# A change to a kernel

A Trainium2 kernel in Tile. Each change is traced through the code before it is run; then its result is given, and at the end why.

## The inputs

From the reference program:

~~~python
D_MODEL = 1024
BATCH = 1
SEQ = 1024
DEPTH = 1
GRID_W = 64
CTX_LEN = 256
D_MIX = D_MODEL
HEAD_DIM = 64
RW_W = D_MIX // 4
RW_H = RW_W // HEAD_DIM
RW_DH = HEAD_DIM
RW_LW = 64
RW_LA = 64
RW_LG = 128
NA_W = D_MIX // 2
NA_H = NA_W // HEAD_DIM
NA_KR = 8
NA_KC = 16
SC_W = D_MIX - RW_W - NA_W
SC_K = 3
PEER_H = 8
PEER_NKEYS = 128
PEER_N = PEER_NKEYS * PEER_NKEYS
PEER_DQ = 256
PEER_TOPK = 16
PEER_CHUNK = 128
NORM_EPS = 1e-6
GN_EPS = 64e-5
NEG_INF = -1e30
IN_SPLITS = (RW_W, RW_W, RW_W, 2 * RW_LW, 2 * RW_LA, RW_LG, NA_W, NA_W, NA_W, SC_W, SC_W, SC_W)
D_IN = sum(IN_SPLITS)
kernel_name = 'hybrid_rwkv7_natten_shortconv_peer_dit'
_drawn_inputs = setup_inputs
def setup_inputs(seed: int = 0) -> dict:
    key = jax.random.key(seed)
    keys = iter(jax.random.split(key, 32))
    nrm = lambda shape, std: std * jax.random.normal(next(keys), shape, jnp.float32)
    L, D = DEPTH, D_MODEL
    return {
        'x': nrm((BATCH, SEQ, D), 1.0),
        'c': nrm((BATCH, D), 1.0),
        'ctx': nrm((BATCH, CTX_LEN, D), 1.0),
        'c_ctx': nrm((D,), 1.0),
        'ada_w': nrm((L, D, 6 * D), 0.5 * D ** -0.5),
        'ada_b': nrm((L, 6 * D), 0.02),
        'norm1_g': 1.0 + nrm((L, D), 0.02),
        'norm2_g': 1.0 + nrm((L, D), 0.02),
        'w_in': nrm((L, D, D_IN), D ** -0.5),
        'rw_w0': jnp.linspace(-5.0, 1.0, RW_W, dtype=jnp.float32) + nrm((L, 2, RW_W), 0.1),
        'rw_w_up': nrm((L, 2, RW_LW, RW_W), 0.5 * RW_LW ** -0.5),
        'rw_a0': nrm((L, 2, RW_W), 0.1),
        'rw_a_up': nrm((L, 2, RW_LA, RW_W), 0.5 * RW_LA ** -0.5),
        'rw_g_up': nrm((L, RW_LG, RW_W), RW_LG ** -0.5),
        'rw_k_k': 0.85 + nrm((L, RW_W), 0.05),
        'rw_k_a': 1.0 + nrm((L, RW_W), 0.05),
        'rw_r_k': nrm((L, RW_H, RW_DH), 0.1),
        'rw_lnx_g': 1.0 + nrm((L, RW_W), 0.02),
        'na_rpb': nrm((L, NA_H, 2 * NA_KR - 1, 2 * NA_KC - 1), 0.1),
        'sc_conv_w': nrm((L, SC_K, SC_W), SC_K ** -0.5),
        'w_out': nrm((L, D_MIX, D), D_MIX ** -0.5),
        'peer_q_w': nrm((L, D, PEER_H * PEER_DQ), D ** -0.5),
        'peer_sub_keys': nrm((L, PEER_H, 2, PEER_NKEYS, PEER_DQ // 2), (PEER_DQ // 2) ** -0.5),
        'peer_u': nrm((L, PEER_N, D), D ** -0.5),
        'peer_v': nrm((L, PEER_N, D), PEER_TOPK ** -0.5),
        'final_g': 1.0 + nrm((D,), 0.02),
    }
def setup_inputs(seed=0):
    import zlib
    import numpy as np
    out = dict(_drawn_inputs(seed))
    spreads = {}
    factors = {'ctx': 2.719,
     'ada_b': 2.822,
     'norm1_g': 6.633,
     'norm2_g': 64.0,
     'rw_w_up': 64.0,
     'rw_a0': 64.0,
     'rw_a_up': 14.946,
     'rw_k_k': 64.0,
     'rw_k_a': 64.0,
     'rw_lnx_g': 64.0,
     'na_rpb': 64.0,
     'final_g': 7.633,
     'c_ctx': 3.387,
     'rw_w0': 8.0,
     'peer_q_w': 3.221,
     'peer_sub_keys': 3.247,
     'peer_u': 3.934,
     'peer_v': 3.206}
    for name, (base, spread) in spreads.items():
        noise = np.random.default_rng([zlib.crc32(name.encode()), seed]).standard_normal(out[name].shape)
        drawn = base * np.exp(spread * noise) if base else spread * noise
        out[name] = jnp.asarray(drawn.astype(out[name].dtype))
    for name, factor in factors.items():
        out[name] = (out[name] * factor).astype(out[name].dtype)
    return out
~~~

## The kernel

This version passes the check below. Parts that the changes do not touch are left out, as marked.

~~~python
import itertools
from contextlib import ExitStack
import numpy as np
import concourse.bass as bass
import concourse.tile as tile
from concourse import mybir
from concourse._compat import with_exitstack
F32 = mybir.dt.float32
F32R = mybir.dt.float32r
BF16 = mybir.dt.bfloat16
I32 = mybir.dt.int32
U32 = mybir.dt.uint32
AF = mybir.ActivationFunctionType
OP = mybir.AluOpType
AX = mybir.AxisListType
P = 128
D = 1024
KD = D // P
TC = 256
TL = 1024
T = TC + TL
TBLK = ((0, 256), (256, 512), (768, 512))
LBLK = ((256, 512), (768, 512))
NCH = T // 64
# ... lines 25 to 27 left out
NCST = 13
GTILES = (0, 6, 7)
DTILES = (1, 2, 3, 4, 5)
SORTED = (0, 1, 2, 3, 6, 4, 5, 7)
GT, NG = len(GTILES), len(GTILES) * P
TD = len(DTILES) * P
GROUPS = ((0, 256), (256, 512), (768, 256))
DBLK = ((0, 256), (256, 384))
EB, VB = 4, 7
PACE = dict(b1=(80, 60), g1=(50, 30), u=340)
REST = (14, 4)
@with_exitstack
def hybrid_kernel(ctx: ExitStack, tc: tile.TileContext, A: dict, out: bass.AP, dbg=None):
    nc = tc.nc
    dbg = dbg or {}
    def tap(name, ap):
        if name in dbg:
            nc.sync.dma_start(dbg[name], ap)
    def pool(name, bufs=1, side="left"):
        return tc.tile_pool(name=name, bufs=bufs, side=side, reuse_waits="tile")
    def ppool(name):
        return tc.tile_pool(name=name, bufs=1, space=bass.MemoryType.PSUM, reuse_waits="tile")
    const = ctx.enter_context(pool("const"))
    dram = ctx.enter_context(tc.tile_pool(name="dram", bufs=1, space=bass.MemoryType.DRAM))
    def cload(name, shape, src):
        t = const.tile(shape, F32, tag=name, name=name)
        nc.sync.dma_start(t, src)
        return t
    d_k = dram.tile([P, 2, T], F32, name="d_k")
    d_kk = dram.tile([P, 2, T], F32, name="d_kk")
    d_r = dram.tile([P, 2, TL], F32, name="d_r")
    d_lw = dram.tile([P, T], F32, name="d_lw")
    d_la = dram.tile([P, T], F32, name="d_la")
    d_gt = dram.tile([P, 2, TL], F32, name="d_gt")
    d_v = dram.tile([T, 256], F32, name="d_v")
    d_q = dram.tile([P, 4, TL], F32, name="d_q")
    d_kn = dram.tile([P, 4, T], F32, name="d_kn")
    d_vn = dram.tile([T, 512], F32, name="d_vn")
    d_y = dram.tile([P, KD, TL], F32, name="d_y")
    d_ys = dram.tile([P, 2, 16, 64], F32, name="d_ys")
    d_x1 = dram.tile([TL, D], F32, name="d_x1")
    d_h2 = dram.tile([NG, D], F32, name="d_h2")
    d_ht = dram.tile([P, KD, P], F32, name="d_ht")
    d_u = dram.tile([P, 2, TL], F32, name="d_u")
    d_zb = dram.tile([P, 2, TL], F32, name="d_zb")
    d_h = dram.tile([P, KD, T], F32, name="d_h")
    d_ge = dram.tile([P * P, TD], F32, name="d_ge")
    d_g = dram.tile([P * P, TD], F32, name="d_g")
    st_w = ExitStack()
    W = [st_w.enter_context(pool("wst", 2, "right"))]
    WT = [W[0], ("w", "wh", "wl"), 2]
    st_n = ExitStack()
    sq = st_n.enter_context(pool("sq", 2, "right"))
    cc = cload("cc", [P, KD, 2], A["cc"])
    crl = W[0].tile([P, D], F32, name="crl", bufs=1)
    crc = sq.tile([P, D], F32, name="crc", bufs=1)
# ... lines 84 to 90 left out
    for t0, n in TBLK:
        xts.append(sq.tile([P, KD, n], F32, name=f"xt{t0}", bufs=1))
    nc.sync.dma_start(xts[0], A["xT"][:, :, 0:TC])
    modT = const.tile([P, 48, 2], F32, name="modT")
    epst = {}
    def eps_tile(v):
        if v not in epst:
            epst[v] = const.tile([P, 1], F32, name=f"eps{len(epst)}")
            nc.vector.memset(epst[v], v)
        return epst[v]
    for v_ in (1e-6, 1e-12, 64e-5):
        eps_tile(v_)
    def rsqrt(pl, dst, ms, n, eps, scale, tag, get=None):
        get = get or (lambda nm: pl.tile([P, n], F32, tag=nm, name=nm, bufs=1))
        y, t = get(tag + "y")[:, :n], get(tag + "t")[:, :n]
        nc.scalar.activation(y, ms, AF.Ln, bias=eps_tile(eps), scale=scale)
        nc.scalar.activation(y, y, AF.Exp, scale=-0.5)
        nc.scalar.activation(t, y, AF.Square)
        nc.vector.scalar_tensor_tensor(t, ms, eps / scale, t, op0=OP.add, op1=OP.mult)
        nc.vector.scalar_tensor_tensor(t, t, -0.5 * scale, y, op0=OP.mult, op1=OP.mult)
        nc.vector.scalar_tensor_tensor(dst, y, 1.5, t, op0=OP.mult, op1=OP.add)
    def mm3(ps, lt, rt, start, stop):
        (lh_, ll_), (rh_, rl_) = lt, rt
        nc.tensor.matmul(ps, lh_, rh_, start=start, stop=False)
        nc.tensor.matmul(ps, lh_, rl_, start=False, stop=False)
        nc.tensor.matmul(ps, ll_, rh_, start=False, stop=stop)
    scc = const.tile([P, KD, 2], F32, name="scc")
    nc.scalar.activation(scc, cc, AF.Tanh, scale=0.5)
    nc.vector.tensor_scalar(scc, scc, 0.5, 0.5, op0=OP.mult, op1=OP.add)
    nc.vector.tensor_mul(scc, scc, cc)
    st_p = ExitStack()
    pw1 = st_p.enter_context(ppool("pw1"))
    NBANK = {"ra": 3, "rb": 2, "ch": 1, "pj": 2}
    def drain(gen):
        for _ in gen:
            pass
    def bank(name, tag):
        return pw1.tile([P, 512], F32, tag=tag, name=name, bufs=NBANK[tag])
    HB = {}
    NWB = 2
    def new_h(blk, i):
        for nm in ("hbh", "hbl"):
            HB[nm] = [W[0].tile([P, 512], F32R, tag=f"{nm}{k}", name=f"{nm}{k}_{blk[0]}{i}", bufs=1) for k in range(KD)]
    def split_h(k, x_, n):
        h1 = HB["hbh"][k][:, :n]
        nc.scalar.copy(h1, x_)
        nc.gpsimd.tensor_tensor(HB["hbl"][k][:, :n], x_, h1.bitcast(F32), op=OP.subtract)
    def load_h(t0, n, i):
        new_h((t0, n), i)
        for k2 in range(KD // 2):
            hf = WT[0].tile([P, 2, 512], F32, tag=WT[1][0], name=f"hf{k2}_{t0}{i}", bufs=NWB)[:, :, :n]
            nc.sync.dma_start(hf, d_h[:, 2 * k2:2 * k2 + 2, t0:t0 + n])
            for j in range(2):
                split_h(2 * k2 + j, hf[:, j, :], n)
    def load_w(m):
        w = WT[0].tile([P, KD, P], F32, tag=WT[1][0], name=f"w{m}", bufs=NWB)
        nc.sync.dma_start(w, A["w_in"][:, m])
        return w
    def split_w(w, name):
        wh = WT[0].tile([P, KD, P], F32R, tag=WT[1][1], name=f"wh{name}", bufs=WT[2])
        nc.scalar.copy(wh, w)
        wl = WT[0].tile([P, KD, P], F32R, tag=WT[1][2], name=f"wl{name}", bufs=WT[2])
        nc.gpsimd.tensor_tensor(wl, w, wh.bitcast(F32), op=OP.subtract)
        return wh, wl
    def sumsq(b):
        n = TBLK[b][1]
        ps = bank(f"ss{b}", "pj")[:, :n]
        for k in range(KD):
            x2 = sq.tile([P, 512], F32, tag="x2", name=f"x2_{b}{k}", bufs=3)[:, :n]
            nc.scalar.activation(x2, xts[b][:, k, :], AF.Square)
            nc.tensor.matmul(ps, ones, x2, start=k == 0, stop=k == KD - 1)
        return ps
    def silu_rows(c_, t):
        nc.scalar.activation(t, c_, AF.Tanh, scale=0.5)
        nc.vector.tensor_scalar(t, t, 0.5, 0.5, op0=OP.mult, op1=OP.add)
        nc.vector.tensor_mul(c_, c_, t)
        return c_
    def ada_rows(pl, m, scbs, bufs):
        w = pl.tile([P, 2, D], F32, tag="awT", name=f"awT{m}", bufs=bufs)
        i = m if m < 8 else m - 8
        nc.sync.dma_start(w, A["ada_wT"][i:i + 2].rearrange("a p d -> p a d"))
        for a in range(2):
            for j, scb in enumerate(scbs):
                o_ = pl.tile([P, D], F32, tag="awo", name=f"awo{m}{a}{j}", bufs=2) if j + 1 < len(scbs) else w[:, a, :]
                nc.vector.tensor_tensor_reduce(o_, w[:, a, :], scb, 1.0, 0.0, OP.mult, OP.add, modT[:, m + a, j:j + 1])
    ss = [sumsq(0)]
    scbs = [silu_rows(c_, sq.tile([P, D], F32, tag="awo", name=f"ct{j}", bufs=2)) for j, c_ in enumerate((crl, crc))]
    for m in range(8, 16, 2):
        w = sq.tile([P, 2, KD, P], F32, tag="aw", name=f"aw{m}", bufs=4)
        nc.sync.dma_start(w, A["ada_w"][:, m - 8:m - 6])
        ps = bank(f"ada{m}", "ra")
        for j in range(2):
            for k in range(KD):
# ... lines 184 to 189 left out
    sc1 = const.tile([P, KD, 2], F32, name="sc1")
    nc.vector.scalar_tensor_tensor(sc1, modT[:, 8:16, :], 1.0,
                                   n1g.unsqueeze(2).to_broadcast([P, KD, 2]), op0=OP.add, op1=OP.mult)
    def normed(b):
        (t0, n), j, x_ = TBLK[b], int(b == 0), xts[b]
        r_ = sq.tile([P, n], F32, name=f"rst{b}", bufs=1)
        rsqrt(sq, r_, ss[b], n, 1e-6, 1.0 / D, f"rn{n}")
        for k in range(KD):
            nc.vector.tensor_mul(x_[:, k, :], x_[:, k, :], r_)
            nc.scalar.activation(x_[:, k, :], x_[:, k, :], AF.Identity, bias=modT[:, k, j:j + 1], scale=sc1[:, k, j:j + 1])
            if b == 0:
                split_h(k, x_[:, k, :], n)
        nc.sync.dma_start(d_h[:, :, t0:t0 + n], x_)
# ... lines 203 to 205 left out
    for b in (1, 2):
        nc.sync.dma_start(xts[b], A["xT"][:, :, TBLK[b][0]:TBLK[b][0] + 512])
        ss.append(sumsq(b))
    n2g = cload("n2g", [P, KD], A["norm2_g"])
    w0t = cload("w0t", [P, 4], A["rw_w0"])
# ... lines 211 to 219 left out
    tap("hT", d_h)
    st_n.close()
    def proj(m, blk, evac):
        wh, wl = split_w(wpre.pop(0) if wpre else load_w(m), m)
        t0, n = blk
        ps = bank(f"pj{m}_{t0}", "pj")
        for k in range(KD):
            mm3(ps[:, :n], (wh[:, k, :], wl[:, k, :]), (HB["hbh"][k][:, :n], HB["hbl"][k][:, :n]), k == 0, k == KD - 1)
        return evac(ps[:, :n], t0, n)
    def stg(name):
        return W[0].tile([P, 512], F32, tag="stg", name=name, bufs=4)
    def spill(dst, off=0, func=None, scale=1.0):
        def f(ps, t0, n):
            s = stg(f"sg{t0}")[:, :n]
            if func is None and scale == 1.0:
                ev = nc.scalar.copy(s, ps)
            else:
                ev = nc.scalar.activation(s, ps, func or AF.Copy, scale=scale)
            nc.scalar.dma_start(dst[:, t0 - off:t0 - off + n], s)
            return ev
        return f
    def spill_tok(dst, c0):
        def f(ps, t0, n):
            s = stg(f"st{t0}")[:, :n]
            nc.scalar.copy(s, ps)
            pt = bank(f"ptk{c0}{t0}", "pj")
            for j in range(n // P):
                nc.tensor.transpose(pt[:, j * P:(j + 1) * P], s[:, j * P:(j + 1) * P], ident)
            s2 = stg(f"st2{t0}")[:, :n]
            ev = nc.scalar.copy(s2, pt[:, :n])
            nc.scalar.dma_start(dst[t0:t0 + n, c0:c0 + P].rearrange("(j p) c -> p j c", p=P),
                                s2.rearrange("p (j c) -> p j c", c=P))
            return ev
        return f
    def kev(h):
        def f(ps, t0, n):
            s = stg(f"ks{h}{t0}")[:, :n]
            nc.scalar.copy(s, ps)
            nc.scalar.dma_start(d_k[:, h, t0:t0 + n], s)
            s2 = stg(f"k2{h}{t0}")[:, :n]
            nc.scalar.activation(s2, s, AF.Square, scale=kkt[:, h:h + 1])
            pn = bank(f"kn{h}{t0}", "pj")
            nc.tensor.matmul(pn[:, :n], onbd, s2, start=True, stop=True)
            rs = stg(f"kr{h}{t0}")[:, :n]
            rsqrt(W[0], rs, pn[:, :n], n, 1e-12, 1.0, f"kn{n}", stg)
            nc.vector.scalar_tensor_tensor(rs, s, kkt[:, h:h + 1], rs, op0=OP.mult, op1=OP.mult)
            nc.sync.dma_start(d_kk[:, h, t0:t0 + n], rs)
        return f
    def gev(ps, t0, n):
        s = stg(f"sg{t0}")
        nc.scalar.activation(s, ps, AF.Tanh, scale=0.5)
        nc.vector.tensor_scalar(s, s, 0.5, 0.5, op0=OP.mult, op1=OP.add)
        for h in range(2):
            pg = bank(f"pg{h}{t0}", "pj")
            nc.tensor.matmul(pg, gup[:, h * P:(h + 1) * P], s, start=True, stop=True)
            s2 = stg(f"gt{h}{t0}")
            nc.scalar.copy(s2, pg)
            nc.scalar.dma_start(d_gt[:, h, t0 - TC:t0 - TC + n], s2)
    def rwkv_inputs(blk):
        proj(6, blk, spill(d_lw, func=AF.Tanh))
        proj(7, blk, spill(d_la))
        for h in range(2):
            proj(2 + h, blk, kev(h))
            proj(4 + h, blk, spill_tok(d_v, h * P))
        if blk[0]:
            for h in range(2):
                proj(h, blk, spill(d_r[:, h, :], TC))
            proj(8, blk, gev)
    def more_ada(n):
        for m in itertools.islice(left, n):
            w = WT[0].tile([P, D], F32, tag=WT[1][0], name=f"awT{m}", bufs=NWB)
            nc.sync.dma_start(w, A["ada_wT"][m - 8])
            nc.vector.tensor_tensor_reduce(w, w, crl, 1.0, 0.0, OP.mult, OP.add, modT[:, m, 0:1])
    def conv_inputs(blk):
        for i in range(2):
            zc = stg(f"zc{i}{blk[0]}")
            yield proj(23 + i, blk, lambda ps, t0, n, zc=zc: nc.scalar.copy(zc, ps))
            def uev(ps, t0, n, i=i, zc=zc):
                ev = nc.vector.tensor_mul(zc, ps, zc)
                nc.sync.dma_start(d_u[:, i, t0 - TC:t0 - TC + n], zc)
                return ev
            yield proj(25 + i, blk, uev)
            yield proj(21 + i, blk, spill(d_zb[:, i, :], TC))
    def head_inputs(blk, na=0):
        for i in range(4):
            more_ada(na)
            yield proj(13 + i, blk, spill(d_kn[:, i, :]))
            yield proj(17 + i, blk, spill_tok(d_vn, i * P))
            if blk[0]:
                more_ada(na)
                yield proj(9 + i, blk, spill(d_q[:, i, :], TC, scale=0.125))
# ... lines 311 to 313 left out
    cst = cw.tile([P, NCST - 3, P], F32, name="cst")
    nc.sync.dma_start(cst, A["cst"][:, 3:, :])
    zt = cw.tile([P, P], F32, name="zt")
    nc.vector.memset(zt, 0.0)
    wup = cw.tile([P, 4, P], F32, name="wup")
    aup = cw.tile([P, 4, P], F32, name="aup")
    nc.sync.dma_start(wup, A["rw_w_up"])
    nc.sync.dma_start(aup, A["rw_a_up"])
    hb = cw.tile([P, 8], F32, name="hb")
    nc.vector.tensor_scalar_mul(hb[:, 0:4], w0t, 0.5)
    nc.vector.tensor_scalar_mul(hb[:, 4:8], a0t, 0.5)
    d1 = cw.tile([P, 4, 65], F32, name="d1")
# ... lines 326 to 336 left out
    RN = {}
    def rot(name, shape, n):
        if name not in RN:
            ts = [cw.tile(shape, F32, name=f"{name}{i}") for i in range(n)]
            for t in ts:
                nc.vector.memset(t, 0.0)
            RN[name] = [ts, 0]
        r = RN[name]
        r[1] += 1
        return r[0][(r[1] - 1) % n]
    def bdv(t):
        return t.rearrange("p c (a b) -> p c a b", a=2)
    def v4(ap):
        return ap.rearrange("p (c t) -> p c t", t=64)
    def b2(ap):
        return ap.unsqueeze(2).to_broadcast([P, 4, 2, 64])
    dgz = d_g.rearrange("(p a) t -> p (a t)", p=P)
    zfill = []
    SYNC = mybir.DependencyInfo(mybir.DependencyClass.Sync, mybir.DependencyReason.DATA)
    def batch(step, d):
        g = 0 if step == 0 else (step if d == 0 else 5 - step)
        c0, t0, lat = 4 * g, 256 * g, g > 0
        last = g in seen
        if lat:
            seen.add(g)
        if last:
            bo = gp.tile([P, 2, 4], F32, tag="bo", name=f"bo{g}", bufs=2)
            tl = t0 - TC
        S = [None, None]
        Y = gp.tile([P, 8, 16], F32, tag="Y", name=f"Y_{step}{d}", bufs=2)
        E16 = gp.tile([P, 8, 16], F32, tag="E16", name=f"E16_{step}{d}", bufs=2)
        lwt = gp.tile([P, 2, 256], F32, tag="lwt", name=f"lwt{step}{d}", bufs=1)
        nc.sync.dma_start(lwt[:, 0, :], d_lw[:, t0:t0 + 256])
        nc.sync.dma_start(lwt[:, 1, :], d_la[:, t0:t0 + 256])
        for h in range(2):
            ci = 2 * d + h
            def gt(name, shape, bufs=1, h=h):
                return gp.tile(shape, F32, tag=name, name=f"{name}_{step}{d}{h}", bufs=bufs)
# ... lines 375 to 400 left out
            for _ in range(2 if step else 0):
# ... lines 402 to 405 left out
                tc.add_manual_dep(zf.ins, first.ins.name, SYNC, reason="one at a time")
# ... lines 407 to 458 left out
            def m4(i):
                return cst[:, i, :].rearrange("p (a b) -> p a b", a=2).unsqueeze(1).to_broadcast([P, 4, 2, 64])
# ... lines 461 to 463 left out
            def msk(dst, src, m):
                nc.vector.tensor_mul(bdv(dst), src.unsqueeze(2).to_broadcast([P, 4, 2, 64]), m)
# ... lines 466 to 486 left out
        yb = gp.tile([P, 8, 16], F32, tag="yb", name=f"yb_{step}{d}", bufs=1)
# ... lines 488 to 492 left out
        for h in range(2):
            s, ci = S[h], 2 * d + h
            gt = s["gt"]
            XT = gt("XT", [P, 4, P], 2)
# ... lines 497 to 502 left out
            X = gt("X", [P, 4, P], 2)
# ... lines 504 to 552 left out
        for i in range(4):
            for h in range(2):
# ... lines 555 to 557 left out
                M = Mst.get(ci)
                if step < 4 or i < 3:
# ... lines 560 to 564 left out
                    Mn = gp.tile([P, 64], F32, tag=f"M{ci}", name=f"M_{step}{ci}{i}", bufs=2)
# ... lines 566 to 574 left out
        y = gp.tile([P, 2, 4, 64], F32, tag="y", name=f"y{step}{d}", bufs=1)
# ... lines 576 to 580 left out
        gs = gp.tile([P, 2, 256], F32, tag="gs", name=f"gs{g}", bufs=1)
# ... lines 582 to 586 left out
        st_ = gp.tile([P, 4, 8], F32, tag="st", name=f"st{g}", bufs=1)
# ... lines 588 to 592 left out
        y2 = gp.tile([P, 4, P], F32, tag="pm", name=f"ysq{g}", bufs=1).rearrange("p c (a b) -> p (c a) b", a=2)
# ... lines 594 to 632 left out
    with pool("cv", 1, "right") as cvp:
        for i in range(2):
            u, zb = cvp.tile([P, TL + 2], F32, tag="cu", name=f"cu{i}"), cvp.tile([P, TL], F32, tag="cz", name=f"cz{i}")
# ... lines 636 to 639 left out
            s_ = cvp.tile([P, TL], F32, tag="cs", name=f"cs{i}")
# ... lines 641 to 645 left out
    def attend(na, qbs, w0, w1, tags, nbuf):
        q0, nq, nk = qbs[0] * P, len(qbs) * P, TC + w1 - w0
        yns = [na.tile([P, 512], F32, tag=f"yn{i}", name=f"yn{qb}", bufs=1) for i, qb in enumerate(qbs)]
        ns = TC + (640 if any(4 <= 2 * qb <= 10 for qb in qbs) else 512)
        for hd in range(8):
            f, half = divmod(hd, 2)
            if not half:
                vN, fs = na.tile([P, nk // P, P], F32, tag="vN", name=f"vN{f}{q0}", bufs=2), slice(f * P, (f + 1) * P)
# ... lines 654 to 656 left out
            kd = na.tile([P, nk], F32, tag="kd", name=f"kd{hd}{q0}", bufs=1)
            kh = na.tile([P, nk], F32R, tag="kh", name=f"kh{hd}{q0}", bufs=nbuf[3])
            qd = na.tile([P, nq], F32, tag="qd", name=f"qd{hd}{q0}", bufs=nbuf[3])
            qs = na.tile([P, nq], F32R, tag="qs", name=f"qs{hd}{q0}", bufs=nbuf[3])
# ... lines 661 to 666 left out
            kl = na.tile([P, nk], F32R, tag="kl", name=f"kl{hd}{q0}", bufs=nbuf[3])
# ... lines 668 to 671 left out
            for i, qb in enumerate(qbs):
# ... lines 673 to 675 left out
                if inner:
                    if bin_ is None:
                        bin_ = na.tile([P, 640], F32, tag="bin", name=f"bin{hd}{qb}", bufs=nbuf[2])
                        nc.sync.dma_start(bin_, A["rpbm"][hd].rearrange("p a b -> p (a b)"))
                    bi = bin_
                else:
                    bi = na.tile([P, 512], F32, tag="bi", name=f"bi{hd}{qb}", bufs=2)
# ... lines 683 to 685 left out
                s = na.tile([P, ns], F32, tag="s", name=f"s{hd}{qb}", bufs=nbuf[0])
                m2 = na.tile([P, 8], F32, tag="m2", name=f"m2{hd}{qb}", bufs=3)
# ... lines 688 to 705 left out
                pT = na.tile([P, ns // P, P], F32, tag="pT", name=f"pT{hd}{qb}", bufs=nbuf[1])
# ... lines 707 to 718 left out
            if half:
                for i0 in range(0, len(qbs), 4):
# ... lines 721 to 724 left out
                    yt = na.tile([P, 4 * P], F32, tag="yt", name=f"yt{f}{q0}{i0}", bufs=1)[:, :n_ * P]
                    nc.scalar.copy(yt, ps[:, :n_ * P])
                    nc.scalar.dma_start(d_y[:, 2 + f, q0 + i0 * P:q0 + (i0 + n_) * P], yt)
    NEG = -3.0e38
    with pool("na", 2, "right") as na:
        drain(attend(na, range(0, 2), 0, 512, ("pj", "pj", "pj"), (2, 2, 1, 2)))
    st_k = ExitStack()
    tk = st_k.enter_context(pool("tk", 1, "right"))
    st_i = ExitStack()
    ip = st_i.enter_context(pool("ip"))
    idx = ip.tile([P, 8, P], I32, name="idx")
    gate = ip.tile([P, 8, P], F32, name="gate")
    sc2 = ip.tile([P, KD], F32, name="sc2")
    nc.vector.scalar_tensor_tensor(sc2, modT[:, 32:40, 0], 1.0, n2g, op0=OP.add, op1=OP.mult)
    tcol = ip.tile([P, 8], F32, name="tcol")
    nc.gpsimd.iota(tcol, pattern=[[P, 8]], base=0, channel_multiplier=1, allow_small_or_imprecise_dtypes=True)
    iota = ip.tile([P, 16], BF16, name="iota")
    nc.gpsimd.iota(iota, pattern=[[1, 16]], base=0, channel_multiplier=0, allow_small_or_imprecise_dtypes=True)
    hd_ = {}
    pace = [None]
    def paced(ins):
        if pace[0] is not None:
            tc.add_manual_dep(ins.ins, pace[0].ins.name, SYNC, reason="in step with the products")
        return ins
    def group(gi, tp_, eng):
        f0, n = GROUPS[gi]
        nt = n // P
        x1 = tp_.tile([P, KD, n], F32, tag="x1", name=f"x1_{gi}")
# ... lines 753 to 755 left out
        else:
            ah = tp_.tile([P, KD, n], F32R, tag="ah", name=f"ah{gi}")
            al = tp_.tile([P, KD, n], F32R, tag="al", name=f"al{gi}")
        for k in (2, 3, 4, 6, 7, 0, 1, 5):
            yk = tp_.tile([P, n], F32, tag="yk", name=f"yk{gi}{k}", bufs=3)
# ... lines 761 to 769 left out
        def to_rows(dst, t0, nt):
            for tt in range(nt):
                for q in range(2):
                    ps = bank(f"xt{gi}{tt}{q}", "ra")
                    for j in range(4):
                        nc.tensor.transpose(ps[:, j * P:(j + 1) * P], x1[:, q * 4 + j, tt * P:(tt + 1) * P], ident)
                    xr = tp_.tile([P, 512], F32, tag="xr", name=f"xr{gi}{tt}{q}", bufs=2)
                    nc.scalar.copy(xr, ps)
                    nc.scalar.dma_start(dst[t0 + tt * P:t0 + (tt + 1) * P, q * 512:(q + 1) * 512], xr)
        pq = bank(f"s2{gi}", "ra")[:, :n]
        for k in range(KD):
            x2 = tp_.tile([P, n], F32, tag="yk", name=f"x2n{gi}{k}", bufs=3)
# ... lines 782 to 784 left out
        r2 = tp_.tile([P, n], F32, tag="r2", name=f"r2{gi}")
        rsqrt(tp_, r2, pq, n, 1e-6, 1.0 / D, "rn2", lambda nm: tp_.tile([P, n], F32, tag=f"yk", name=f"{nm}{gi}", bufs=3))
        if gi != 1:
            ah = tp_.tile([P, KD, n], F32R, tag="ah", name=f"hh{gi}")
            al = tp_.tile([P, KD, n], F32R, tag="al", name=f"hl{gi}")
# ... lines 790 to 799 left out
        for hp2 in range(16):
# ... lines 801 to 804 left out
            keys = tp_.tile([P, P], F32, tag="keys", name=f"keys{gi}{hp2}", bufs=2)
            nc.sync.dma_start(keys, A["keysT"][hp2])
            qh = tp_.tile([P, n], F32, tag="qh", name=f"qh{gi}{hp2}", bufs=2)
            nc.scalar.copy(qh, ps)
            ps = bank(f"sc{gi}{hp2}", "ra")
            for tt in range(nt):
                nc.tensor.matmul(ps[:, tt * P:(tt + 1) * P], qh[:, tt * P:(tt + 1) * P], keys, start=True, stop=True)
            so = tp_.tile([P, n], F32, tag="so", name=f"so{gi}{hp2}", bufs=3)
            ev = nc.scalar.copy(so, ps[:, :n])
            for tt in range(nt):
                top_keys(f0 // P + tt, hp2, so[:, tt * P:(tt + 1) * P])
            yield ev
    tops = {}
    def top_keys(tt, hp2, s_):
        if hp2 == 0:
            tops[tt] = (tk.tile([P, 16, 16], F32, tag="tv", name=f"tv{tt}", bufs=6), tk.tile([P, 16, 16], U32, tag="ti", name=f"ti{tt}", bufs=6))
        tv, ti = tops[tt]
        nc.vector.max(tv[:, hp2, 0:8], s_)
        nc.vector.max_index(ti[:, hp2, 0:8], tv[:, hp2, 0:8], s_)
        nc.vector.match_replace(s_, tv[:, hp2, 0:8], s_, NEG)
        nc.vector.max(tv[:, hp2, 8:16], s_)
        nc.vector.max_index(ti[:, hp2, 8:16], tv[:, hp2, 8:16], s_)
    def topk(tt):
        tv, ti = tops[tt]
        tf = tk.tile([P, 8, 2, 16], BF16, tag="tf", name=f"tf{tt}")
        nc.scalar.copy(tf.rearrange("p a b c -> p (a b c)"), ti.rearrange("p a b -> p (a b)"))
        tvv = tv.rearrange("p (h s) n -> p h s n", s=2)
        a_, b_ = tvv[:, :, 0, :], tvv[:, :, 1, :]
        cand = tk.tile([P, 8, 50], F32, tag="cand", name=f"cand{tt}")
        cpos = 0
        for i0, i1 in ((0, 1), (1, 2), (2, 3), (3, 4), (4, 5), (5, 8), (8, 16)):
            ni, nj = i1 - i0, 16 // (i0 + 1) if i0 < 8 else 1
            dst = cand[:, :, cpos:cpos + ni * nj].rearrange("p h (i j) -> p h i j", j=nj)
            nc.vector.tensor_add(dst, a_[:, :, i0:i1].unsqueeze(3).to_broadcast([P, 8, ni, nj]),
                                 b_[:, :, 0:nj].unsqueeze(2).to_broadcast([P, 8, ni, nj]))
            cpos += ni * nj
        ts_ = tk.tile([P, 8, 16], F32, tag="ts", name=f"ts{tt}")
        tpx = tk.tile([P, 8, 16], U32, tag="tpx", name=f"tpx{tt}")
        for h in range(8):
# ... lines 844 to 848 left out
            nc.vector.max_index(tpx[:, h, 8:16], ts_[:, h, 8:16], s_)
            yield
        pf = tk.tile([P, P], BF16, tag="pf", name=f"pf{tt}")
        nc.scalar.copy(pf, tpx.rearrange("p a b -> p (a b)"))
        pb = tk.tile([P, 2, P], BF16, tag="pb", name=f"pb{tt}")
        starts = [16, 24, 29, 33, 36, 38, 40, 42, 43, 44, 45, 46, 47, 48, 49]
        widths = [16, 8, 5, 4, 3, 2, 2, 2] + [1] * 7
        nc.vector.tensor_scalar(pb[:, 0, :], pf, float(starts[0]), None, op0=OP.is_ge)
        nc.vector.scalar_tensor_tensor(pb[:, 1, :], pb[:, 0, :], -float(widths[0]), pf, op0=OP.mult, op1=OP.add)
        for s0, w_ in zip(starts[1:], widths[1:]):
            e_ = tk.tile([P, P], BF16, tag="e_", name=f"e{tt}{s0}", bufs=2)
            nc.vector.tensor_scalar(e_, pf, float(s0), None, op0=OP.is_ge)
            nc.vector.scalar_tensor_tensor(pb[:, 1, :], e_, -float(w_), pb[:, 1, :], op0=OP.mult, op1=OP.add)
            nc.vector.tensor_add(pb[:, 0, :], pb[:, 0, :], e_)
        yield
        ij = tk.tile([P, 2, 8, 16], F32, tag="ij", name=f"ij{tt}")
        for s in range(2):
            eq = tk.tile([P, P, 16], BF16, tag="eq", name=f"eq{tt}{s}")
# ... lines 867 to 870 left out
            nc.vector.tensor_reduce(ij[:, s], e4, op=OP.add, axis=AX.X)
            yield
        i_, j_ = (ij[:, s].rearrange("p a b -> p (a b)") for s in range(2))
        if tt in GTILES:
            nc.vector.scalar_tensor_tensor(idx[:, tt, :], i_, 128.0, j_, op0=OP.mult, op1=OP.add)
        else:
            nc.vector.scalar_tensor_tensor(i_, i_, 128.0, j_, op0=OP.mult, op1=OP.add)
            nc.vector.tensor_scalar(idx[:, tt, :], i_, float(TD), tcol[:, DTILES.index(tt):DTILES.index(tt) + 1], op0=OP.mult, op1=OP.add)
        g_ = gate[:, tt, :].rearrange("p (a b) -> p a b", a=8)
        nc.vector.tensor_sub(g_, ts_, ts_[:, :, 0:1].to_broadcast([P, 8, 16]))
        nc.scalar.activation(g_, g_, AF.Exp)
        gs = tk.tile([P, 8], F32, tag="gs", name=f"gs{tt}")
        nc.vector.tensor_reduce(gs, g_, op=OP.add, axis=AX.X)
        nc.vector.reciprocal(gs, gs)
        nc.vector.tensor_mul(g_, g_, gs.unsqueeze(2).to_broadcast([P, 8, 16]))
    gflat = d_g.rearrange("a t -> (a t)").unsqueeze(1)
    scats, last_scat = [], []
    def scatter(tt):
        prev, mine = zfill, []
        for h in range(8):
            cur = []
            for s in range(16 * h, 16 * h + 16):
                st = paced(nc.gpsimd.indirect_dma_start(out=gflat, out_offset=bass.IndirectOffsetOnAxis(ap=idx[:, tt, s:s + 1], axis=0),
                                                        in_=gate[:, tt, s:s + 1], in_offset=None, compute_op=OP.add))
                for c in scats:
                    tc.declare_no_dep(st.ins, c.ins, reason="columns of other tokens")
                for c in cur:
                    tc.declare_no_dep(st.ins, c.ins, reason="distinct experts of one head")
                for c in prev:
                    tc.add_manual_dep(st.ins, c.ins.name, SYNC, reason="sums of the heads in turn")
                cur.append(st)
                yield
            prev = cur
            mine += cur
        scats.extend(mine)
        last_scat.extend(prev)
    def split(pl, src, shape, tag, name, bufs, eng):
        w = pl.tile(shape, F32, tag=tag, name=name, bufs=2)
        nc.sync.dma_start(w, src)
        wh = pl.tile(shape, F32R, tag=tag + "h", name=name + "h", bufs=bufs)
        nc.scalar.copy(wh, w)
        wl = pl.tile(shape, F32R, tag=tag + "l", name=name + "l", bufs=bufs)
        eng.tensor_tensor(wl, w, wh.bitcast(F32), op=OP.subtract)
        return wh, wl
    ex = st_i.enter_context(pool("ex"))
    st_u = ExitStack()
    du = st_u.enter_context(pool("du"))
    st_w = ExitStack()
    W[0] = st_w.enter_context(pool("wst2", 2, "right"))
    WT[:] = du, ("u", "uh", "ul"), 3
    with pool("tp") as tp_:
        drain(group(0, tp_, nc.gpsimd))
    g2b = ex.tile([P, D], F32, name="g2b")
    for q in range(2):
        ps = bank(f"g2{q}", "pj")
        for j in range(4):
            k = q * 4 + j
            dg = ex.tile([P, P], F32, tag="dg", name=f"dgx{k}")
            nc.vector.tensor_scalar_mul(dg, ident, modT[:, 40 + k, 0:1])
            nc.tensor.matmul(ps[:, j * P:(j + 1) * P], ones, dg, start=True, stop=True)
        nc.scalar.copy(g2b[:, q * 512:(q + 1) * 512], ps)
    UVB, AHEAD = 7, 4
    def finish(tt, *parts):
        x1r, fg, acc = (ex.tile([P, D], F32, tag="uv", name=f"{n_}{tt}", bufs=UVB) for n_ in ("x1r", "fg", "fin"))
        nc.sync.dma_start(x1r, d_x1[tt * P:(tt + 1) * P, :])
        nc.sync.dma_start(fg, A["final_g"])
        for q, part in enumerate(parts):
            d_ = slice(q * 512, (q + 1) * 512)
            nc.vector.tensor_mul(acc[:, d_], part, g2b[:, d_])
        nc.vector.tensor_add(acc, acc, x1r)
        sm = ex.tile([P, 2], F32, tag="sm", name=f"sm{tt}", bufs=2)
        nc.scalar.activation(x1r, acc, AF.Square, accum_out=sm[:, 0:1])
        rsqrt(ex, sm[:, 1:2], sm[:, 0:1], 1, 1e-6, 1.0 / D, "fn")
        nc.vector.scalar_tensor_tensor(acc, acc, sm[:, 1:2], fg, op0=OP.mult, op1=OP.mult)
        nc.sync.dma_start(out[tt * P:(tt + 1) * P, :], acc)
    def rows(tab, tt, use):
        q = []
        for s in range(P):
            r = ex.tile([P, D], F32, tag="uv", name=f"r{tab[5:]}{tt}_{s}", bufs=UVB)
            paced(nc.gpsimd.indirect_dma_start(out=r, out_offset=None, in_=A[tab],
                                               in_offset=bass.IndirectOffsetOnAxis(ap=idx[:, tt, s:s + 1], axis=0)))
            q.append(r)
            if len(q) > AHEAD:
                use(s - AHEAD, q.pop(0))
            yield
        for i in range(AHEAD):
            use(P - AHEAD + i, q.pop(0))
    def gathered():
        for i, tt in enumerate(GTILES):
            while tt not in sorted_:
                next(srt)
            h2 = ex.tile([P, D], F32, tag="h2", name=f"h2_{tt}")
            nc.sync.dma_start(h2, d_h2[i * P:(i + 1) * P, :])
            act = ex.tile([P, P], F32, tag="act", name=f"act{tt}", bufs=2)
            yield from rows("peer_u", tt, lambda s, u: nc.vector.tensor_tensor_reduce(
                u, u, h2, 1.0, 0.0, OP.mult, OP.add, act[:, s:s + 1]))
            w = ex.tile([P, P], F32, tag="gw", name=f"gw{tt}", bufs=2)
            nc.scalar.activation(w, act, AF.Gelu_apprx_tanh)
            nc.vector.tensor_mul(w, w, gate[:, tt, :])
            acc = ex.tile([P, D], F32, tag="acc", name=f"acc{tt}")
            def add(s, v):
                if s == 0:
                    nc.vector.tensor_scalar_mul(acc, v, w[:, 0:1])
                else:
                    nc.vector.scalar_tensor_tensor(acc, v, w[:, s:s + 1], acc, op0=OP.mult, op1=OP.add)
            yield from rows("peer_v", tt, add)
            finish(tt, acc[:, :512], acc[:, 512:])
    gat = gathered()
    done = [0]
    def advance(n):
        while done[0] < n:
            done[0] += 1
            next(gat, None)
    def sorts():
        for tt in SORTED:
            yield from topk(tt)
            sorted_.append(tt)
            yield
    def chain():
        for tt in DTILES:
            while tt not in sorted_:
                next(srt)
            yield from scatter(tt)
    sorted_, srt, sca = [], sorts(), chain()
    gbase, sdone = [0], [0]
    def beside(gen, n, ng, ns=0, nsort=0, upto=None):
        g0, s0 = gbase[0], sdone[0]
        for i, ins in enumerate(gen):
            pace[0] = ins
            advance(g0 + (i + 1) * ng // n)
            for _ in range(nsort):
                if upto not in sorted_:
                    next(srt)
            while sdone[0] < s0 + (i + 1) * ns // n:
                sdone[0] += 1
                next(sca, None)
        while upto is not None and upto not in sorted_:
            next(srt)
        gbase[0] = g0 + ng
    while 0 not in sorted_:
        next(srt)
    load_h(*TBLK[2], 2)
    def heads():
        hin = head_inputs(TBLK[2])
        for i in range(4):
            yield next(hin)
        with pool("nb1") as na:
            for i, ev in enumerate(attend(na, range(2, 6), 0, 1024, ("ra", "rb", "ch"), (3, 2, 1, 1))):
                yield ev
                if i % 3 == 2:
                    next(hin, None)
    beside(heads(), 36, *PACE["b1"])
    st_w.close()
    hb2 = st_u.enter_context(pool("hb2"))
    hd_["h2"] = [hb2.tile([P, KD, TD], F32R, name=n_) for n_ in ("h2h", "h2l")]
    h2h, h2l = hd_["h2"]
    with pool("tp1", 1, "right") as tp_:
        ht = du.tile([P, KD, P], F32, tag="u", name="ht", bufs=2)
        nc.sync.dma_start(ht, d_ht)
        nc.scalar.copy(h2h[:, :, :P], ht)
        nc.vector.tensor_tensor(h2l[:, :, :P], ht, h2h[:, :, :P].bitcast(F32), op=OP.subtract)
        beside(group(1, tp_, nc.gpsimd), 24, *PACE["g1"])
    n0, s0 = gbase[0], sdone[0]
    def last_tiles():
        with pool("nb", 2, "right") as na:
            yield from attend(na, range(6, 8), 512, 1024, ("ra", "rb", "ch"), (3, 2, 1, 1))
        yield from range(REST[0])
        with pool("tp2", 1, "right") as tp_:
            for i, ev in enumerate(group(2, tp_, nc.vector)):
                if i < 8 or i % 2:
                    yield ev
                if i == 7:
                    yield from range(REST[1])
    rest, opened = last_tiles(), True
    for e in range(P):
        while sdone[0] < s0 + (e + 1) * (TD - s0 + 24) // P:
            sdone[0] += 1
            next(sca, None)
        opened = opened and next(rest, False) is not False
        for _ in range(e % 2 if opened else 2):
            if not (opened and SORTED[len(sorted_)] in GTILES):
                next(srt, None)
        advance(min(n0 + (e + 1) * PACE["u"] // P, 2 * P if opened else 6 * P))
        uh, ul = split(du, A["peer_ut"][e], [P, KD, P], "u", f"du{e}", 3, nc.vector)
        ge = hb2.tile([P, TD], F32, tag="ge", name=f"ge{e}", bufs=3)
        for t0, n in DBLK:
            ps = bank(f"ds{e}_{t0}", "pj")[:, :n]
            for k in range(KD):
                mm3(ps, (uh[:, k, :], ul[:, k, :]), (h2h[:, k, t0:t0 + n], h2l[:, k, t0:t0 + n]), k == 0, k == KD - 1)
            ev = nc.scalar.activation(ge[:, t0:t0 + n], ps, AF.Gelu_apprx_tanh)
        pace[0] = ev
        nc.scalar.dma_start(d_ge[e * P:(e + 1) * P, :], ge)
    drain(sca)
    drain(srt)
    st_u.close()
    st_k.close()
    dn = st_i.enter_context(pool("dn", 1, "right"))
    NT2 = 2 * TD // P
    stay = [bank(f"dp{i}", t) for i, t in enumerate(("ra", "ra", "ra", "rb", "rb", "pj", "pj"))]
    dacc = dn.tile([P, NT2 - len(stay), 512], F32, name="dacc")
    NGRP = P // EB
    for g in range(NGRP):
        ws, vs = [], []
        for j in range(EB):
            e = g * EB + j
            wt = dn.tile([P, TD], F32, tag="dw", name=f"dw{e}", bufs=2)
            nc.sync.dma_start(wt, d_ge[e * P:(e + 1) * P, :])
            gt_ = dn.tile([P, TD], F32, tag="dg", name=f"dgt{e}", bufs=1)
            ld = nc.sync.dma_start(gt_, d_g[e * P:(e + 1) * P, :])
            for c in last_scat:
                tc.add_manual_dep(ld.ins, c.ins.name, SYNC, reason="all gates in place")
            nc.vector.tensor_mul(wt, wt, gt_)
            wh = dn.tile([P, TD], F32R, tag="dwh", name=f"dwh{e}", bufs=VB)
            nc.scalar.copy(wh, wt)
            wl = dn.tile([P, TD], F32R, tag="dwl", name=f"dwl{e}", bufs=VB)
            nc.vector.tensor_tensor(wl, wt, wh.bitcast(F32), op=OP.subtract)
            ws.append((wh, wl))
            vs.append(split(dn, A["peer_v"][e * P:(e + 1) * P, :], [P, D], "v", f"dv{e}", VB, nc.gpsimd))
        def acc_of(i, ps, first, last):
            tt, q = divmod(i, 2)
            c_, d_ = slice(tt * P, (tt + 1) * P), slice(q * 512, (q + 1) * 512)
            for j in range(EB):
                mm3(ps, (ws[j][0][:, c_], ws[j][1][:, c_]), (vs[j][0][:, d_], vs[j][1][:, d_]), first and j == 0, last and j == EB - 1)
        nr, k = NT2 - len(stay), 0
        for r in range(nr):
            ps = bank(f"dq{g}{r}", "ch")
            acc_of(len(stay) + r, ps, True, True)
            if g == 0:
                pace[0] = nc.scalar.copy(dacc[:, r], ps)
            else:
                pace[0] = nc.vector.tensor_add(dacc[:, r], ps, dacc[:, r])
            for i in range(r * len(stay) // nr, (r + 1) * len(stay) // nr):
                acc_of(i, stay[i], g == 0, g == NGRP - 1)
            n1 = n0 + PACE["u"]
            advance(n1 + (g * nr + r + 1) * (GT * 2 * P - n1) // (NGRP * nr - 4))
    advance(10 ** 6)
    for tt in range(TD // P):
        finish(DTILES[tt], *(stay[i] if i < len(stay) else dacc[:, i - len(stay)] for i in (2 * tt, 2 * tt + 1)))
    st_i.close()
    st_p.close()
    tap("yT", d_y)
def layout(inputs):
# ... lines 1113 to 1142 left out
    lo = np.clip(ci - 8, 0, 48)
    ok = (ci[None, :] >= lo[:, None]) & (ci[None, :] < lo[:, None] + 16)
    dc = np.clip(ci[None, :] - ci[:, None] + 15, 0, 30)
    t = np.where(ok[None, None], rpb[:, :, dc], np.float32(-1e30)).transpose(0, 2, 1, 3)
    b = np.full((8, P, 16, 64), -1e30, np.float32)
    b[:, :64, 0:15] = t
# ... lines 1149 to 1156 left out
    o["keysT"] = c(f["peer_sub_keys"][0].reshape(16, P, P).transpose(0, 2, 1))
    o["peer_ut"] = c(f["peer_u"][0].T.reshape(KD, P, P, P).transpose(2, 1, 0, 3))
    o["peer_u"], o["peer_v"] = c(f["peer_u"][0]), c(f["peer_v"][0])
    o["final_g"] = c(np.broadcast_to(f["final_g"], (P, D)))
    i, j = np.arange(P)[:, None], np.arange(P)[None, :]
    same = i // 64 == j // 64
    k = np.zeros((P, NCST, P), np.float32)
    tri = {C_S0: i < j, C_I0: i <= j, C_S1: i > j, C_I1: i >= j}
    k[:, C_ID] = i == j
    k[:, C_BD] = same
    for c_, t_ in tri.items():
        k[:, 3 + c_] = same & t_
    for c_, b_ in ((C_L16, 16), (C_L32, 32)):
        k[:, 3 + c_] = (i // (2 * b_) == j // (2 * b_)) & (i // b_ != j // b_)
    k[:, C_ONE] = 1
    k[:, 3 + C_STK, :64] = (i % 64) == j[:, :64]
    k[:, 3 + C_STK, 64:80] = (i % 16) == j[:, :16]
    k[:, 3 + C_M16] = i // 16 == j // 16
    for c_, t_ in ((C_X0, (i % 64) < j), (C_X1, (i % 64) > j)):
        k[:, 3 + c_, :64] = (((i % 64) // 16 == j // 16) & t_)[:, :64]
    o["cst"] = k
    return o
def kernel(**inputs):
    import concourse.bacc as _bacc
    from concourse.bass_utils import run_bass_kernel_spmd as _run
    nc = _bacc.Bacc("TRN2", target_bir_lowering=False, num_devices=1)
    arrays, args = {}, {}
    for name, a in layout(inputs).items():
        arrays[f"in_{name}_dram"] = a
        args[name] = nc.dram_tensor(f"in_{name}_dram", a.shape, mybir.dt.from_np(a.dtype), kind="ExternalInput").ap()
    o = nc.dram_tensor("out_0_dram", (TL, D), F32, kind="ExternalOutput").ap()
    with tile.TileContext(nc, schedule_with_timeline_sim=True) as tc:
        hybrid_kernel(tc, args, o)
    r = _run(nc, [arrays], core_ids=[0])
    return r.results[0]["out_0_dram"].reshape(1, TL, D)
~~~

## The check

Each version is built for the chip and then run in the instruction-level simulator with its race detector on. The run must end, and the outputs must be finite and agree with the reference within bounds. A version can fail by a data race, a semaphore race, a deadlock, NaN or inf, wrong values, a read of memory that it has not written, or a refusal by the build. The simulator fills memory that was never written with NaN and refuses most reads of bytes that still belong to an earlier tile. Tile gives a tile its slot at its first write; tiles of one tag take their slots in the order in which the code first writes them, while other ready work may be reordered; a deadlock over slots is found when the kernel is built. The race detector takes semaphore waits and drains, with what follows from them, as order. Queue order serves between TensorE's matmuls and transposes, except in the row-tile case below; on another engine it does not order a compute instruction's write after an earlier compute instruction's read, whatever the distance. It also counts as data races, when nothing orders them, two engines on one PSUM bank and 32-partition quadrant, reads included; two matmuls from different row tiles of one tiling mode into one bank and quadrant; and two Pool instructions in which different Q7 cores both read or both write the same 16 partitions, the cores being counted from each operand's start partition. A wait on an engine's compute instruction covers its earlier compute instructions. Most reads of SBUF or PSUM bytes last written under another tensor's name are refused, padding included.

## Change 1, to the kernel above

~~~diff
--- before.py
+++ after.py
@@ -34,7 +34,8 @@
 GROUPS = ((0, 256), (256, 512), (768, 256))
 DBLK = ((0, 256), (256, 384))
 EB, VB = 4, 7
-PACE = dict(b1=(80, 60), g1=(50, 30), u=340)
+PACE = dict(b1=(80, 60), g1=(50, 30), u=230, f=190)
+E1, FEB, FVB = 96, 2, 3
 REST = (14, 4)
 @with_exitstack
 def hybrid_kernel(ctx: ExitStack, tc: tile.TileContext, A: dict, out: bass.AP, dbg=None):
@@ -1042,67 +1043,86 @@
                 if i == 7:
                     yield from range(REST[1])
     rest, opened = last_tiles(), True
-    for e in range(P):
-        while sdone[0] < s0 + (e + 1) * (TD - s0 + 24) // P:
+    def up(e):
+        uh, ul = split(du, A["peer_ut"][e], [P, KD, P], "u", f"du{e}", 3, nc.vector)
+        ge = hb2.tile([P, TD], F32, tag="ge", name=f"ge{e}", bufs=3)
+        for t0, n in DBLK:
+            ps = bank(f"ds{e}_{t0}", "pj")[:, :n]
+            for k in range(KD):
+                mm3(ps, (uh[:, k, :], ul[:, k, :]), (h2h[:, k, t0:t0 + n], h2l[:, k, t0:t0 + n]), k == 0, k == KD - 1)
+            pace[0] = nc.scalar.activation(ge[:, t0:t0 + n], ps, AF.Gelu_apprx_tanh)
+        return ge
+    def weigh(pl, e, wt, nb, eng):
+        gt_ = pl.tile([P, TD], F32, tag="dg", name=f"dgt{e}", bufs=1)
+        ld = nc.sync.dma_start(gt_, d_g[e * P:(e + 1) * P, :])
+        for c in last_scat:
+            tc.add_manual_dep(ld.ins, c.ins.name, SYNC, reason="all gates in place")
+        nc.vector.tensor_mul(wt, wt, gt_)
+        wh = pl.tile([P, TD], F32R, tag="dwh", name=f"dwh{e}", bufs=nb)
+        nc.scalar.copy(wh, wt)
+        wl = pl.tile([P, TD], F32R, tag="dwl", name=f"dwl{e}", bufs=nb)
+        nc.vector.tensor_tensor(wl, wt, wh.bitcast(F32), op=OP.subtract)
+        return wh, wl, *split(pl, A["peer_v"][e * P:(e + 1) * P, :], [P, D], "v", f"dv{e}", nb, eng)
+    NT2 = 2 * TD // P
+    NST = 5
+    parts, stay = {}, []
+    def down(blocks, tags, first, last):
+        name = f"{len(parts)}"
+        parts[name] = None
+        def acc_of(i, ps, first, last):
+            tt, q = divmod(i, 2)
+            c_, d_ = slice(tt * P, (tt + 1) * P), slice(q * 512, (q + 1) * 512)
+            for j, (wh, wl, vh, vl) in enumerate(blocks):
+                mm3(ps, (wh[:, c_], wl[:, c_]), (vh[:, d_], vl[:, d_]), first and j == 0, last and j == len(blocks) - 1)
+        nr = NT2 - NST
+        for r in range(nr):
+            ps = bank(f"dq{name}_{r}", tags[r % len(tags)])
+            acc_of(NST + r, ps, True, True)
+            if first:
+                ev = nc.scalar.copy(dacc[:, r], ps)
+            else:
+                ev = nc.vector.tensor_add(dacc[:, r], ps, dacc[:, r])
+            for i in range(r * NST // nr, (r + 1) * NST // nr):
+                acc_of(i, stay[i], first, last)
+            yield ev
+    for e in range(E1):
+        while sdone[0] < s0 + (e + 1) * (TD - s0 + 24) // E1:
             sdone[0] += 1
             next(sca, None)
         opened = opened and next(rest, False) is not False
         for _ in range(e % 2 if opened else 2):
             if not (opened and SORTED[len(sorted_)] in GTILES):
                 next(srt, None)
-        advance(min(n0 + (e + 1) * PACE["u"] // P, 2 * P if opened else 6 * P))
-        uh, ul = split(du, A["peer_ut"][e], [P, KD, P], "u", f"du{e}", 3, nc.vector)
-        ge = hb2.tile([P, TD], F32, tag="ge", name=f"ge{e}", bufs=3)
-        for t0, n in DBLK:
-            ps = bank(f"ds{e}_{t0}", "pj")[:, :n]
-            for k in range(KD):
-                mm3(ps, (uh[:, k, :], ul[:, k, :]), (h2h[:, k, t0:t0 + n], h2l[:, k, t0:t0 + n]), k == 0, k == KD - 1)
-            ev = nc.scalar.activation(ge[:, t0:t0 + n], ps, AF.Gelu_apprx_tanh)
-        pace[0] = ev
-        nc.scalar.dma_start(d_ge[e * P:(e + 1) * P, :], ge)
+        advance(min(n0 + (e + 1) * PACE["u"] // E1, 2 * P if opened else 6 * P))
+        nc.scalar.dma_start(d_ge[e * P:(e + 1) * P, :], up(e))
     drain(sca)
     drain(srt)
+    st_k.close()
+    da = st_i.enter_context(pool("da", 1, "right"))
+    dacc = da.tile([P, NT2 - NST, 512], F32, name="dacc")
+    stay = [bank(f"dp{i}", t) for i, t in enumerate(("ra", "ra", "ra", "rb", "rb"))]
+    n1, NF = n0 + PACE["u"], (P - E1) // FEB
+    with pool("df", 1, "right") as df:
+        held = None
+        for g in range(NF + 1):
+            new = [weigh(df, e, up(e), FVB, nc.gpsimd) for e in range(E1 + g * FEB, E1 + (g + 1) * FEB)] if g < NF else None
+            advance(n1 + (g + 1) * PACE["f"] // (NF + 1))
+            if held:
+                drain(down(held, ("ch",), g == 1, False))
+            held = new
     st_u.close()
-    st_k.close()
+    n1 += PACE["f"]
     dn = st_i.enter_context(pool("dn", 1, "right"))
-    NT2 = 2 * TD // P
-    stay = [bank(f"dp{i}", t) for i, t in enumerate(("ra", "ra", "ra", "rb", "rb", "pj", "pj"))]
-    dacc = dn.tile([P, NT2 - len(stay), 512], F32, name="dacc")
-    NGRP = P // EB
+    NGRP = E1 // EB
     for g in range(NGRP):
-        ws, vs = [], []
-        for j in range(EB):
-            e = g * EB + j
+        blocks = []
+        for e in range(g * EB, (g + 1) * EB):
             wt = dn.tile([P, TD], F32, tag="dw", name=f"dw{e}", bufs=2)
             nc.sync.dma_start(wt, d_ge[e * P:(e + 1) * P, :])
-            gt_ = dn.tile([P, TD], F32, tag="dg", name=f"dgt{e}", bufs=1)
-            ld = nc.sync.dma_start(gt_, d_g[e * P:(e + 1) * P, :])
-            for c in last_scat:
-                tc.add_manual_dep(ld.ins, c.ins.name, SYNC, reason="all gates in place")
-            nc.vector.tensor_mul(wt, wt, gt_)
-            wh = dn.tile([P, TD], F32R, tag="dwh", name=f"dwh{e}", bufs=VB)
-            nc.scalar.copy(wh, wt)
-            wl = dn.tile([P, TD], F32R, tag="dwl", name=f"dwl{e}", bufs=VB)
-            nc.vector.tensor_tensor(wl, wt, wh.bitcast(F32), op=OP.subtract)
-            ws.append((wh, wl))
-            vs.append(split(dn, A["peer_v"][e * P:(e + 1) * P, :], [P, D], "v", f"dv{e}", VB, nc.gpsimd))
-        def acc_of(i, ps, first, last):
-            tt, q = divmod(i, 2)
-            c_, d_ = slice(tt * P, (tt + 1) * P), slice(q * 512, (q + 1) * 512)
-            for j in range(EB):
-                mm3(ps, (ws[j][0][:, c_], ws[j][1][:, c_]), (vs[j][0][:, d_], vs[j][1][:, d_]), first and j == 0, last and j == EB - 1)
-        nr, k = NT2 - len(stay), 0
-        for r in range(nr):
-            ps = bank(f"dq{g}{r}", "ch")
-            acc_of(len(stay) + r, ps, True, True)
-            if g == 0:
-                pace[0] = nc.scalar.copy(dacc[:, r], ps)
-            else:
-                pace[0] = nc.vector.tensor_add(dacc[:, r], ps, dacc[:, r])
-            for i in range(r * len(stay) // nr, (r + 1) * len(stay) // nr):
-                acc_of(i, stay[i], g == 0, g == NGRP - 1)
-            n1 = n0 + PACE["u"]
-            advance(n1 + (g * nr + r + 1) * (GT * 2 * P - n1) // (NGRP * nr - 4))
+            blocks.append(weigh(dn, e, wt, VB, nc.gpsimd))
+        for r, ev in enumerate(down(blocks, ("ch", "pj", "pj"), False, g == NGRP - 1)):
+            pace[0] = ev
+            advance(n1 + (g * 5 + r + 1) * (GT * 2 * P - n1) // (NGRP * 5 - 4))
     advance(10 ** 6)
     for tt in range(TD // P):
         finish(DTILES[tt], *(stay[i] if i < len(stay) else dacc[:, i - len(stay)] for i in (2 * tt, 2 * tt + 1)))
~~~

### Trace

1. Hunks in order.
   - The constants: `PACE` u goes from 340 to 230, f=190 is new, and `E1, FEB, FVB = 96, 2, 3`.
   - The up product becomes `up(e)`. It uses du tags u/uh/ul, the hb2 tag ge and the pj banks.
   - The gate product and splits become `weigh`, with tags dg, dwh, dwl and v/vh/vl.
   - The down product becomes the generator `down`, with banks dq and the five `stay` banks.
   - The e loop shortens to 96 trips.
   - `st_k.close()` moves ahead of `st_u.close()`. New right pools `da` (dacc) and `df` appear.
   - A fused loop covers experts 96..127, and `dn` handles 0..95.

2. Names and closures. `stay = []` is rebound later to the five banks in the same function, and `dacc` is assigned before the first `down` runs. Both are looked up when the generator body executes, so they resolve. `parts` gets a key per call, which keeps the bank names unique. `finish` has its own `*parts`.

3. Coverage of experts. NF = 32//2 = 16. At g=0, `new` is 96,97 and nothing is held. At g=1, `new` is 98,99 and `down` takes 96,97 with first=True. At g=15, `new` is 126,127 and `down` takes 124,125. At g=16, `new` is None and `down` takes 126,127. Then NGRP=24 covers 0..95, with last=True at g=23. Every expert is used once. `d_ge` is written for rows of e<96 and read for exactly those.

4. Accumulation flags. NT2=10 and NST=5, so nr=5 and `range(r*5//5, (r+1)*5//5)` gives i=r. Each stay bank gets start=True only at the first matmul of block 96, and stop at the end of block 95. The stays own whole banks (ra×3, rb×2), and the dq banks (ch, later pj too) are others, so no `first_mm` clears a stay's bits. The Trainium skill's PSUM page says that the clear covers one bank only. For dacc, r=0..4 is copied at first=True and added to afterwards, so every column is written before it is read. `tensor_add(dacc[:, r], ps, dacc[:, r])` has one PSUM input, which is legal. `finish` maps i=5..9 to dacc 0..4.

5. Does the scatter chain now overrun the sorting? SORTED puts 6 before 4, so the 385th `next(sca)` forces `topk(6)`, which needs `tops[6]` complete. Here s0=90, and the target is 90+(e+1)*574//96. At e=48 it is 90+292=382. At e=49 it is 90+298=388, so tile 4 is reached at e=49. The `rest` generator yields about 16 (attend, one per head and block, judged from the 36 in `beside(heads(), 36, ...)`), then 14, 8, 4 and 8, which is 50 in all.

6. That last sum must be redone: 16+14=30, +8=38, +4=42, +8=50. The generator therefore gives yields at e=0..49. The loop order matters: within trip e, the scatter `while` runs before `next(rest)`. At e=49 the scatter step sees only the yields of e≤48, which is 49 of them.

7. What has been traced after 49 yields? For group 2, i=0..7 are yields 31..38, the four pauses are 39..42, and i=9,11,...,23 are yields 43..50. Yield 49 is i=21, where hp2=13 if products are i=8..23. Steps i=22 and 23 (hp2=14 and 15) come only with yield 50, at e=49 after the scatters.

8. Does the 385th `next(sca)` really happen at e=49 before that? The condition is `while sdone[0] < 388`, starting from 382, so calls 383..388 run. Tiles 1, 2 and 3 give 384 yields. Call 385 resumes `chain` past tile 3 and enters `while tt not in sorted_` with tt=4. If 1, 2 and 3 are sorted, `srt` then runs tile 6's `topk`. It reads `tv, ti = tops[6]`, which exists since hp2=0 was traced. The first instruction, `nc.scalar.copy(tf..., ti...)`, reads all of ti, whose hp2=14 and 15 columns have no writer traced yet.

9. Is s0 right? `beside(heads(), 36, *PACE["b1"])` passes ng=80, ns=60, and g1 passes ns=30. Each ends with sdone at its full count if the generator gives 36 and 24 items: 60, then 90. Heads gives 4+32=36, which agrees with 8 heads × 4 blocks, and range(6,8) then gives 16. Group gives 24, of which 16 come from the printed `yield ev` in the hp2 loop, so 8 come from the left-out lines. They should precede the hp2 loop, since `i < 8` and REST[1] split there. The old pacing is a comparison: 90+(e+1)*574//128 reaches 385 when (e+1)*574 ≥ 37760, so at e=65, well past e=49. The new rate moves this point from 65 to 49, one step before group 2 ends.

10. Could tile 6 already be sorted, or skipped? The `opened and SORTED[...] in GTILES` guard blocks only the direct `next(srt)`. It does not cover `chain`. `advance` is capped at 2*P=256 while opened, and the 256 yields of tile 0 end there, so it does not enter tile 6. `chain` has no such guard, so nothing stops the early `topk(6)`.

11. The consequence. tv and ti for tile 6 take the slots of tile 0 (bufs=6), whose bytes belonged to `tv0`/`ti0`. The columns for hp2=14 and 15 under the new name are unwritten when read. The later-traced `max` becomes a write after that read, so Tile keeps it behind. The simulator refuses such a read, of bytes last written under another tile's name. The order is fixed by trace order, so this holds on every schedule.

12. Remaining places. FVB=3 with four blocks alive: dwh99 needs dwh96's slot, which is released by a `down` traced later. That `down` needs only blocks 96 and 97, ch, the ra/rb banks and dacc. The paced gathers wait on `up`'s activation, so there is no cycle. Space: da+df add 10240+50688=60928 bytes, against tk+tp1 of at least 61792 printed beside the same du and hb2, so it fits. Right-side pools close last-in first-out, and `rest` has ended by e=50. `weigh` reads `d_g` after `drain(sca)`, with `last_scat` full.

13. Weighing. The only fault found is the early `topk(6)` at e=49. It rests on a count of 50 yields, of which 16 (attend) and 8 (group) are inferred from the totals 36 and 24. A miscount of one would spare it. The forecast is a read of tile 6's key columns before they are written.

Verdict before the run: it reads memory that it has not written, or goes out of bounds (chance of passing: 23 in 100).

### Result

The version read memory that it had not written, or went out of bounds.

~~~text
RuntimeError: Attempt to read data for sbuf tensor tv6_19506 (id: 2592) accessed memory that's potentially conflicting with
  - tv0_8880 (line 821, id: 1428)
~~~

## Trying a fix

Step 8 found this fault: scatter call 385 at e=49 forces `topk(6)` before group 2 finishes its keys. The message's `tv6` bytes still belong to `tv0`, its line 821 tile. Like `advance`, the scatter count needs a cap while `opened` holds: the 3*P calls of tiles 1 to 3.

~~~diff
--- before.py
+++ after.py
@@ -1087,5 +1087,5 @@
             yield ev
     for e in range(E1):
-        while sdone[0] < s0 + (e + 1) * (TD - s0 + 24) // E1:
+        while sdone[0] < min(s0 + (e + 1) * (TD - s0 + 24) // E1, 3 * P if opened else TD + 24):
             sdone[0] += 1
             next(sca, None)
~~~

While `opened` holds, `chain` stops after 384 calls, so `topk(6)` is traced only once `rest` is exhausted and all sixteen key columns of tile 6 are written, whatever the left-out counts are. By the printed counts the scatters catch up with 16 calls at e=51. The risk is a second fault, hidden so far, in the fused loop or in `dn`; slots and space there were already accepted by the build. Chance of passing: 80 in 100.

The patched version passed the check.

The pass confirms the cap as a cure; nothing was run on a chip. By the recount it holds back four scatter calls at e=49 and ten in all by e=50. The forecast's "whatever the left-out counts are" goes too far: it holds only if `rest` ends within the 96 trips, since the `drain(sca)` after them has no cap. The forecast's "By the printed counts" is loose: e=51 rests on the inferred 16 and 8, guesses at left-out lines. Moving the scatter `while` below `next(rest, False)` should also do by the same counts, but with no yield to spare: yield 50 comes at e=49, the trip that demands tile 6. That variant was not run.

## Why change 1 failed

The deciding rule is in the code: `chain` calls `next(srt)` in `SORTED` order without the `GTILES` guard, so its first demand for tile 4 sorts tile 6 first. Before the change, the divisor `// P` put that demand at e=65, after `last_tiles()` had ended. By the code, a chip would be harmed (not run): head 7 of tile 6 would be ranked from stale keys of tile 0, giving wrong experts and gates.

The trace in hindsight. The forecast was right. Steps 7 to 11 decided it, and they recount correctly, as do 60928 and 61792 bytes in step 12. Steps 5 and 9 rested on inferred counts of 16 for `attend` and 8 for the left-out part of `group`. With 8 for `group`, the failing result bounds the count for `attend` from one side: one fewer would have spared tile 6, while a slightly larger count would have failed too. So step 13's "A miscount of one would spare it" is too wide. Step 8 names the `ti` copy, which is first in code order; the message names `tv`, which the same early `topk(6)` reads on another engine. The space and slot doubts of step 12 are settled for build and simulator by the pass of the patched version.

To carry over. When a loop over interleaved generators is shortened and its pacing divisor changed, recompute the trip at which each consumer first demands a tile, forced demands in a fixed order included. Compare it with the trip at which that tile's last writer is traced.
